# A change to a kernel

A Trainium2 kernel in Tile for eight cores. Each change is traced through the code before it is run; then its result is given, and at the end why.

## The inputs

From the reference program:

~~~python
D_MODEL = 1024
BATCH = 1
SEQ = 1024
DEPTH = 2
CHUNK = 64
SSD_HEADS = 16
SSD_HEAD_DIM = 64
SSD_INNER = SSD_HEADS * SSD_HEAD_DIM
SSD_GROUPS = 2
SSD_STATE = 128
SSD_CONV = 4
SSD_CHUNK = CHUNK
SSD_CONV_DIM = SSD_INNER + 2 * SSD_GROUPS * SSD_STATE
SGU_BLOCK = 128
SGU_GROUPS = 8
SGU_WIDTH = 1024
SGU_GROUP_DIM = SGU_WIDTH // SGU_GROUPS
EVEN_IN = SSD_INNER + SSD_CONV_DIM + SSD_HEADS + 2 * SGU_WIDTH
EVEN_MIX = SSD_INNER + SGU_WIDTH
DIFF_HEADS = 8
DIFF_HEAD_DIM = 64
DIFF_V_DIM = 2 * DIFF_HEAD_DIM
DIFF_QK = DIFF_HEADS * 2 * DIFF_HEAD_DIM
Q_BLOCK = 128
D_FF = 4 * D_MODEL
DEEPNORM_ALPHA = (2 * DEPTH) ** 0.25
DEEPNORM_BETA = (8 * DEPTH) ** -0.25
N_EVEN = (DEPTH + 1) // 2
N_ODD = DEPTH // 2
LN_EPS = 1e-5
kernel_name = 'hybrid_ssd_sgu_diffattn_deepnorm'
~~~

The reference program's inputs, by name, type and shape, before any split over the cores:

~~~text
x: bfloat16 [1, 1024, 1024]
even_w_in: bfloat16 [1, 1024, 4624]
even_conv_w: bfloat16 [1, 4, 1536]
even_conv_b: bfloat16 [1, 1536]
even_dt_bias: bfloat16 [1, 16]
even_a_log: bfloat16 [1, 16]
even_d: bfloat16 [1, 16]
even_ssd_norm_w: bfloat16 [1, 1024]
even_sgu_ln_g: bfloat16 [1, 1024]
even_sgu_ln_b: bfloat16 [1, 1024]
even_sgu_w: bfloat16 [1, 8, 128, 128]
even_sgu_b: bfloat16 [1, 8, 128]
even_w_out: bfloat16 [1, 2048, 1024]
odd_w_qkv: bfloat16 [1, 1024, 3072]
odd_lambda_q1: bfloat16 [1, 64]
odd_lambda_k1: bfloat16 [1, 64]
odd_lambda_q2: bfloat16 [1, 64]
odd_lambda_k2: bfloat16 [1, 64]
odd_subln_w: bfloat16 [1, 128]
odd_w_out: bfloat16 [1, 1024, 1024]
ln_mix_g: bfloat16 [2, 1024]
ln_mix_b: bfloat16 [2, 1024]
ln_ffn_g: bfloat16 [2, 1024]
ln_ffn_b: bfloat16 [2, 1024]
mlp_w_up: bfloat16 [2, 1024, 4096]
mlp_w_down: bfloat16 [2, 4096, 1024]
~~~

## The kernel

This version passes the check below. Parts that the changes do not touch are left out, as marked.

~~~python
import contextlib
import math
import ml_dtypes
import numpy as np
import concourse.bass as bass
import concourse.tile as tile
from concourse import mybir
from concourse.libnrt import (
    PhysicalAddress,
    get_dma_mask_from_physical,
    logical_to_physical_core_id,
)
BF = mybir.dt.bfloat16
F32 = mybir.dt.float32
ALU = mybir.AluOpType
ACT = mybir.ActivationFunctionType
AX = mybir.AxisListType
GROUPS = [list(range(8))]
P = 128
ALPHA = 4.0 ** 0.25
EPS = 1e-5
LAM_INIT = 0.8 - 0.6 * math.exp(-0.3)
def input_shard_spec():
    r = ("core_a", "core_b", "hbm")
    return {
        "even_dt_bias": (None, r),
        "even_a_log": (None, r),
        "even_d": (None, r),
        "mlp_w_up": (None, None, "hbm"),
        "mlp_w_down": (None, "hbm", None),
    }
def chip_cores(arm):
    me = arm.logical % 8
    base = arm.logical - me
    return me, [logical_to_physical_core_id(base + q, arm.node_id_4, trn_type="TRN2") for q in range(8)]
def engines_of(mask, n):
    m, got = 0, 0
    for e in range(16):
        if mask >> e & 1 and got < n:
            m |= 1 << e
            got += 1
    return m
def send_to(cc, sem, phys, mask, src, dst):
    pa = PhysicalAddress.from_phys(phys)
    return bass.RemoteDMATransfer(
        dma_engine_mask=mask, srcs=[src], dsts=[bass.Dst(dst, rid=pa.rid, pnc=pa.pnc, write_sem=sem.sem)]
    )
def alltoall_send(tc, cc, moves):
    for arm in tc.SwitchCoreId([mybir.EngineType.Pool], n=128):
        me, phys = chip_cores(arm)
        for sem, dst, src in moves:
            far = [q for q in range(8) if get_dma_mask_from_physical(phys[me], phys[q]) != 0xFFFF]
            taken, ts = 0, []
            for q in far + [q for q in range(8) if q not in far]:
                m = engines_of(get_dma_mask_from_physical(phys[me], phys[q]) & ~taken, 2)
                taken |= m
                ts.append(send_to(cc, sem, phys[q], m, src[:, q, :], dst[:, me, :]))
            cc.remote_dma_fused(ts)
    def wait():
        for sem, dst, _ in moves:
            cc.wait_inc(sem, 16, acquire=[dst])
    return wait
def alltoall(tc, cc, moves):
    alltoall_send(tc, cc, moves)()
def swap_pair(tc, cc, moves):
    for arm in tc.SwitchCoreId([mybir.EngineType.Pool], n=128):
        me, phys = chip_cores(arm)
        for sem, dst, src in moves:
            cc.remote_dma_fused([send_to(cc, sem, phys[me ^ 1], 0xFFFF, src, dst)])
    for sem, dst, _ in moves:
        cc.wait_inc(sem, 16, acquire=[dst])
def gather_first(tc, moves):
    every = [d for ds, _ in moves for d in ds]
    with tc.collective(replica_groups=GROUPS, shared_outs=every, sems=2 * len(moves)) as cc:
        for arm in tc.SwitchCoreId([mybir.EngineType.Pool], n=128):
            me, phys = chip_cores(arm)
            for i, (dsts, src) in enumerate(moves):
                m = get_dma_mask_from_physical(phys[me], phys[0])
                cc.remote_dma_fused([send_to(cc, cc.sems[2 * i + me // 4], phys[0], m, src, dsts[me])])
        for arm in tc.SwitchCoreId([mybir.EngineType.Pool], n=128):
            me, phys = chip_cores(arm)
            if me == 0:
                for i, (dsts, _) in enumerate(moves):
                    for g in range(2):
                        ranks = range(4 * g, 4 * g + 4)
                        n = sum(bin(get_dma_mask_from_physical(phys[q], phys[0])).count("1") for q in ranks)
                        cc.wait_inc(cc.sems[2 * i + g], n, acquire=[dsts[q] for q in ranks])
def bc(ap, pos, n):
    a = ap.unsqueeze(pos)
    s = list(a.shape)
    s[pos] = n
    return a.broadcast_to(s)
def kernel(tc, ins, outs):
    nc = tc.nc
# ... lines 95 to 99 left out
    w_out1 = ins["odd_w_out"][0]
    pid = nc.partition_id()
    g4 = pid // 4
    i = np.arange(128)
    cst = np.zeros((128, 4, 128), np.float32)
    cst[:, 0] = np.eye(128)
    cst[:, 1] = (i[:, None] <= i[None, :])
    cst[:, 2] = (i[:, None] > i[None, :])
    cst[:, 3] = 1.0
    cst_d = nc.inline_tensor(cst.astype(ml_dtypes.bfloat16), "cst_tab")
# ... lines 110 to 117 left out
    for h in range(8):
        d = i[None, :] - i[:, None]
        corr[h] = np.where(d > 0, -2.0 * slopes[h] * d, 0.0)
        corr[h][(i[None, :] // 64) > (i[:, None] // 64)] = -1e30
    corr_d = nc.inline_tensor(corr.astype(ml_dtypes.bfloat16), "corr_tab")
    with (
        tc.sbuf_pool(name="const", bufs=1) as cp,
        tc.sbuf_pool(name="wts", bufs=9) as wp1,
        tc.sbuf_pool(name="work", bufs=1) as sp,
        tc.sbuf_pool(name="tmp", bufs=2) as tp,
        tc.psum_pool(name="psA0", bufs=2) as pa0,
        contextlib.ExitStack() as late,
    ):
        def s2(name):
            return sp.tile([P, 8, 128], BF, name=name, tag="s2", bufs=10)
        ssd_scope = contextlib.ExitStack()
        ssp = ssd_scope.enter_context(tc.sbuf_pool(name="ssd", bufs=1))
        def load(dst, src, eng=None):
            return (eng or nc.sync).dma_start(out=dst, in_=src)
        y_rcv = sp.tile([P, 8, 128], BF, name="y_rcv")
        cc_y = contextlib.ExitStack()
        cy = cc_y.enter_context(tc.collective(replica_groups=GROUPS, sems=1, shared_outs=[y_rcv[:]]))
        pcnt = [0]
        def psA(dt=F32):
            pcnt[0] += 1
            pool = pools[pcnt[0] % len(pools)]
            return pool.tile([P, 512] if dt == F32 else [P, 1024], dt, name="psA", tag="psA")
        pbs = contextlib.ExitStack()
        pa1 = pbs.enter_context(tc.psum_pool(name="psA1", bufs=2))
        pb = pbs.enter_context(tc.psum_pool(name="psB", bufs=2))
        pools = [pa0, pa1]
        def narrow():
            pbs.close()
            pn = pbs.enter_context(tc.psum_pool(name="psN", bufs=6, reuse_waits="tile"))
            pools[:] = [pa0, pn, pn, pn]
        def psB():
            return pb.tile([P, 1024], F32, name="psB", tag="psB")
        mhalf = cp.tile([P, 1], F32, name="mhalf")
        nc.vector.memset(mhalf[:], -0.5)
        epsb = cp.tile([P, 1], F32, name="epsb")
        nc.vector.memset(epsb[:], EPS)
        last = [None]
        def mm(*a, **k):
            last[0] = nc.tensor.matmul(*a, **k)
            return last[0]
        def tr(*a, **k):
            last[0] = nc.tensor.transpose(*a, **k)
            return last[0]
        def keep_warm(n, ps=None):
            ps = ps or psA()
            order = mybir.DependencyInfo(mybir.DependencyClass.NoSync, mybir.DependencyReason.SCHED_ONLY)
            for _ in range(n):
                prev = last[0] and last[0].ins.name
                mm(ps[:], lhsT=ident, rhs=consts[:].rearrange("p a b -> p (a b)"), start=True, stop=True)
                if prev:
                    tc.add_manual_dep(last[0].ins, prev, order, reason="keep PE warm")
        def rsqrt_act(out, v, scale=1.0):
            nc.scalar.activation(out, v, ACT.Ln, bias=epsb[:], scale=scale)
            nc.scalar.activation(out, out, ACT.Exp, scale=-0.5)
        def rsqrt(v):
            nc.gpsimd.tensor_tensor(out=v, in0=v, in1=mhalf[:].broadcast_to(list(v.shape)), op=ALU.pow)
        nc.scalar.preload_act_table_set("natural_log_exp_and_others")
        consts = cp.tile([P, 4, 128], BF, name="consts")
        nc.sync.dma_start(out=consts[:], in_=cst_d[:])
        ident, tri, low, ones = (consts[:, j, :] for j in range(4))
        x_sb = [ssp.tile([P, 1024], BF, name="x_sb", tag="x_sb", bufs=4) for _ in range(8)]
        wssd = ssp.tile([P, 8, 514], BF, name="wssd", tag="wssd")
# ... lines 185 to 195 left out
        hp = cp.tile([P, 3, 2], BF, name="hp")
# ... lines 197 to 199 left out
        prm = cp.tile([P, 128], BF, name="prm")
# ... lines 201 to 206 left out
        prm2 = cp.tile([P, 128], BF, name="prm2")
        nc.gpsimd.memset(prm2[:], 0.0)
        for j, nme in enumerate(("ln_mix_g", "ln_mix_b", "ln_ffn_g", "ln_ffn_b")):
            nc.gpsimd.dma_start(
                out=prm2[16 * j : 16 * j + 16, :], in_=ins[nme][:, :].rearrange("l (j p) -> (l j) p", p=P)
            )
        nc.gpsimd.dma_start(out=prm2[64:72, :], in_=ins["even_ssd_norm_w"][0].rearrange("(j p) -> j p", p=P))
        nc.gpsimd.dma_start(out=prm2[72:73, :], in_=ins["odd_subln_w"][:, :])
        lams = cp.tile([P, 4, 64], BF, name="lams")
        for j, nme in enumerate(("q1", "k1", "q2", "k2")):
            nc.gpsimd.dma_start(out=lams[:, j, :], in_=ins[f"odd_lambda_{nme}"][0].partition_broadcast(P))
        def rowbc(ap, n, name):
            tl = cp.tile([P, n], BF, name=name)
            nc.sync.dma_start(out=tl[:], in_=ap.partition_broadcast(P))
            return tl
        def cols(w, c0):
            return w.rearrange("(k p) n -> p k n", p=P)[:, :, c0 : c0 + 512]
        def rows(w, r0):
            return w[r0 : r0 + 512, :].rearrange("(k p) n -> p k n", p=P)
        U0 = 2576
        queue = [(f"u{j}", cols(w_in, U0 + 512 * j)) for j in (2, 3, 0, 1)]
        queue += [(f"wo0_{r}", rows(w_out0, 512 * r)) for r in (2, 3, 0, 1)]
        def queue_mlp(l):
            for q in range(4):
                queue.append((f"up{l}_{q}", cols(ins["mlp_w_up"][l], 512 * q)))
            for q in range(4):
                queue.append((f"dn{l}_{q}", rows(ins["mlp_w_down"][l], 512 * q)))
        queue_mlp(0)
        for nme, c0 in (("k", 1024), ("q", 0), ("v", 2048)):
            for q in range(2):
                queue.append((f"{nme}{q}", cols(w_qkv, c0 + 512 * q)))
        queue += [(f"wo1_{r}", rows(w_out1, 512 * r)) for r in range(2)]
        queue_mlp(1)
        W, wpool = {}, {}
        def feed(pool, gate=None):
            if not queue:
                return
            nme, src = queue.pop(0)
            tl = pool.tile(list(src.shape), BF, name="wchunk", tag="wchunk")
            W[nme], wpool[nme] = tl, pool
            if gate is not None:
                nc.gpsimd.tensor_copy(out=tl[0:1, 0, 0:1], in_=gate)
            load(tl[:], src)
        def done(nme, gate=None):
            feed(wpool[nme], gate)
        xT = ssp.tile([P, 8, 1024], BF, name="xT")
        ev = [0]
        def evac(dst, src):
            ev[0] += 1
            if ev[0] % 2:
                nc.vector.tensor_copy(out=dst, in_=src)
            else:
                nc.scalar.copy(out=dst, in_=src)
        def transpose8(dst, src, split=False):
            pt = psA(BF)
            for k in range(8):
                tr(pt[:, k * 128 : (k + 1) * 128], src[:, k * 128 : (k + 1) * 128], ident)
            p3 = pt[:].rearrange("p (k t) -> p k t", k=8)
            if split:
                nc.vector.tensor_copy(out=dst[:, 0:5], in_=p3[:, 0:5])
                nc.scalar.copy(out=dst[:, 5:8], in_=p3[:, 5:8])
            else:
                evac(dst, p3)
        pre = ssp.tile([P, 3, 1027], BF, name="pre")
        nc.vector.memset(pre[:, :, 0:3], 0.0)
        xbc = ssp.tile([P, 3, 1024], BF, name="xbc")
        zs = ssp.tile([P, 1024], BF, name="zs")
        for t in range(2):
            feed(wp1)
        slg = rowbc(ins["even_sgu_ln_g"][0], 1024, "slg")
        slb = rowbc(ins["even_sgu_ln_b"][0], 1024, "slb")
        sgw = cp.tile([P, 8, 128], BF, name="sgw")
        nc.sync.dma_start(out=sgw[:], in_=ins["even_sgu_w"][0].rearrange("g t s -> t g s"))
        sgb = cp.tile([1, 8, 128], BF, name="sgb")
        nc.sync.dma_start(out=sgb[:], in_=ins["even_sgu_b"][:, :, :])
        for t in range(2):
            feed(wp1)
        for t in range(5):
            feed(wp1)
        corr_t = cp.tile([P, 128], BF, name="corr_t")
        nc.sync.dma_start(out=corr_t[:], in_=corr_d[bass.ds(pid, 1)].rearrange("o p k -> (o p) k"))
        fing = rowbc(ins["ln_ffn_g"][1], 1024, "fing")
        finb = rowbc(ins["ln_ffn_b"][1], 1024, "finb")
        dt_ps = psB()
        def in_dt(b):
            for k in range(8):
                mm(
                    dt_ps[:, b * 2 : b * 2 + 2], lhsT=xT[:, k, b * 128 : (b + 1) * 128], rhs=wssd[:, k, 512:514],
                    start=k == 0, stop=k == 7,
                )
        def in_proj(j, halves=(0, 1)):
            for half in halves:
                sl = slice(half * 512, half * 512 + 512)
                ps = psA()
                for k in range(8):
                    mm(
                        ps[:], lhsT=wssd[:, k, j * 128 : (j + 1) * 128], rhs=xT[:, k, sl], start=k == 0, stop=k == 7
                    )
                if j < 2:
                    nc.scalar.copy(out=pre[:, j, 3 + half * 512 : 515 + half * 512], in_=ps[:])
                elif j == 2:
                    nc.vector.tensor_copy(out=pre[:, j, 3 + half * 512 : 515 + half * 512], in_=ps[:])
                else:
                    nc.scalar.activation(zs[:, sl], ps[:], ACT.Silu)
        def conv_dve(j):
            acc = ssp.tile([P, 1024], F32, name="acc", tag="acc", bufs=2)
            nc.vector.tensor_scalar(
                out=acc[:], in0=pre[:, j, 0:1024], scalar1=convw[:, j, 0:1], scalar2=None, op0=ALU.mult
            )
            for q in range(1, 4):
                nc.vector.scalar_tensor_tensor(
                    out=acc[:], in0=pre[:, j, q : q + 1024], scalar=convw[:, j, q : q + 1], in1=acc[:],
                    op0=ALU.mult, op1=ALU.add,
                )
            nc.scalar.activation(xbc[:, j, :], acc[:], ACT.Silu, bias=convb[:, j : j + 1])
        def conv(j):
            for half in range(2):
                ps = psA()
                for q in range(4):
                    mm(
                        ps[:], lhsT=dgw[:, q, :], rhs=pre[:, j, half * 512 + q : half * 512 + q + 512],
                        start=q == 0, stop=q == 3,
                    )
                nc.scalar.activation(
                    xbc[:, j, half * 512 : half * 512 + 512], ps[:], ACT.Silu, bias=convb[:, j : j + 1]
                )
        with tc.manual_schedule(engines={mybir.EngineType.PE}):
            for half in range(2):
                for b in range(half * 4, half * 4 + 4):
                    transpose8(xT[:, :, b * 128 : (b + 1) * 128], x_sb[b], True)
                if half == 0:
                    in_proj(0, (0,))
                for b in range(half * 4, half * 4 + 4):
                    in_dt(b)
            in_proj(0, (1,))
        pcol = cp.tile([P, 16], F32, name="pcol")
        pt = psA(BF)
        tr(pt[:, 0:128], prm[:], ident)
        nc.vector.tensor_copy(out=pcol[:], in_=pt[:, 0:16])
        convw = pcol[:, 0:12].rearrange("p (j q) -> p j q", q=4)
        convb = pcol[:, 12:15]
        alph = cp.tile([P, 128], BF, name="alph")
        nc.vector.tensor_scalar(out=alph[:], in0=ident, scalar1=ALPHA, scalar2=None, op0=ALU.mult)
        dgw = cp.tile([P, 4, 128], BF, name="dgw")
        for j in (2,):
            for q in range(4):
                nc.vector.tensor_scalar(
                    out=dgw[:, q, :], in0=ident, scalar1=convw[:, j, q : q + 1], scalar2=None, op0=ALU.mult
                )
        dgd = cp.tile([P, 128], BF, name="dgd")
        nc.gpsimd.tensor_tensor(out=dgd[0:64, :], in0=ident[0:64, :], in1=hp[0:64, 2, 0:1].broadcast_to([64, 128]), op=ALU.mult)
        nc.gpsimd.tensor_tensor(out=dgd[64:128, :], in0=ident[64:128, :], in1=hp[64:128, 2, 1:2].broadcast_to([64, 128]), op=ALU.mult)
        dtr = cp.tile([P, 8, 2], F32, name="dtr")
        nc.vector.tensor_tensor(
            out=dtr[:], in0=dt_ps[:, 0:16].rearrange("p (c h) -> p c h", h=2), in1=bc(hp[:, 0, :], 1, 8), op=ALU.add
        )
        sp1 = cp.tile([P, 16], F32, name="sp1")
        dtr2 = dtr[:].rearrange("p c h -> p (c h)")
        nc.vector.tensor_scalar(out=sp1[:], in0=dtr2, scalar1=-1.0, scalar2=None, op0=ALU.mult)
        nc.vector.tensor_tensor(out=sp1[:], in0=sp1[:], in1=dtr2, op=ALU.min)
        nc.scalar.activation(sp1[:], sp1[:], ACT.Exp)
        nc.scalar.activation(sp1[:], sp1[:], ACT.Ln, bias=1.0)
        dt = cp.tile([P, 16], F32, name="dt")
        nc.vector.scalar_tensor_tensor(out=dt[:], in0=dtr2, scalar=0.0, in1=sp1[:], op0=ALU.max, op1=ALU.add)
        av = cp.tile([P, 2], F32, name="av")
        nc.scalar.activation(av[:], hp[:, 1, :], ACT.Exp)
        lp = cp.tile([P, 2, 64], F32, name="lp")
        nc.gpsimd.tensor_tensor(out=lp[:], in0=lams[:, 0::2, :], in1=lams[:, 1::2, :], op=ALU.mult)
        ls = cp.tile([P, 2], F32, name="ls")
        nc.vector.tensor_reduce(out=ls[:], in_=lp[:], axis=AX.X, op=ALU.add)
        nlam = cp.tile([P, 1], F32, name="nlam")
        nc.scalar.activation(ls[:], ls[:], ACT.Exp)
        da = cp.tile([P, 16], F32, name="da")
# ... lines 380 to 383 left out
        R2 = [ssp.tile([P, 2, 4, 128], BF, name="R2", tag="x_sb", bufs=4) for _ in range(4)]
        for e in range(16):
            Rh, Rl = R2[e // 4][:, 0, e % 4, :], R2[e // 4][:, 1, e % 4, :]
            nc.vector.tensor_scalar(out=Rh, in0=tri, scalar1=da[:, e : e + 1], scalar2=None, op0=ALU.mult)
            nc.vector.scalar_tensor_tensor(
                out=Rl, in0=tri, scalar=da[:, e : e + 1], in1=Rh, op0=ALU.mult, op1=ALU.subtract
            )
        in_proj(1)
        DT = ssp.tile([P, 16, 128], BF, name="DT")
        EA = ssp.tile([P, 16, 128], BF, name="EA")
        eend = cp.tile([P, 16], F32, name="eend")
        for q in range(4):
            for lhs, dst in ((low, DT), (ones, EA)):
                ps = psA()
                mm(ps[:], lhsT=lhs, rhs=R2[q][:, 0], start=True, stop=False)
                mm(ps[:], lhsT=lhs, rhs=R2[q][:, 1], start=False, stop=True)
                p3 = ps[:].rearrange("p (c t) -> p c t", t=128)
                nc.scalar.activation(dst[:, q * 4 : q * 4 + 4, :], p3, ACT.Exp)
                if dst is EA:
                    nc.scalar.activation(eend[:, q * 4 : q * 4 + 4], p3[:, :, 127], ACT.Exp)
        in_proj(2)
        for j in range(2):
            conv_dve(j)
        conv(2)
        in_proj(3)
        nc.vector.tensor_scalar(
            out=nlam[:], in0=ls[:, 1:2], scalar1=ls[:, 0:1], scalar2=-LAM_INIT, op0=ALU.subtract, op1=ALU.add
        )
        pcol2 = cp.tile([P, 80], F32, name="pcol2")
        pt = psA(BF)
        tr(pt[:, 0:128], prm2[:], ident)
        nc.vector.tensor_copy(out=pcol2[:], in_=pt[:, 0:80])
        nwf = pcol2[:, 64:72]
        subc = cp.tile([P, 1], F32, name="subc")
        nc.vector.tensor_scalar(out=subc[:], in0=pcol2[:, 72:73], scalar1=1.0 - LAM_INIT, scalar2=None, op0=ALU.mult)
        def lncols(which, l):
            o = 32 * which + 8 * l
            return pcol2[:, o : o + 8], pcol2[:, o + 16 : o + 24]
        xoT = s2("xoT")
        nc.vector.tensor_copy(out=xoT[:], in_=xT[:, :, bass.ds(pid * 128, 128)])
        pt = psA(BF)
        for c in range(8):
            tr(pt[:, c * 128 : (c + 1) * 128], xbc[:, 0, c * 128 : (c + 1) * 128], ident)
        xdt = ssp.tile([P, 16, 64], BF, name="xdt", tag="x_sb", bufs=4)
        nc.vector.tensor_tensor(
            out=xdt[:], in0=pt[:].rearrange("p (c d) -> p c d", d=64), in1=bc(dt[:], 2, 64), op=ALU.mult
        )
        xw = ssp.tile([P, 16, 64], BF, name="xw", tag="x_sb", bufs=4)
        nc.vector.tensor_tensor(out=xw[:], in0=xdt[:], in1=bc(DT[:, :, 127], 2, 64), op=ALU.mult)
        Bt = ssp.tile([P, 8, 128], BF, name="Bt", tag="x_sb", bufs=4)
        pt = psA(BF)
        for c in range(8):
            tr(pt[:, c * 128 : (c + 1) * 128], xbc[:, 1, c * 128 : (c + 1) * 128], ident)
        evac(Bt[:], pt[:].rearrange("p (c n) -> p c n", n=128))
        cbm = ssp.tile([P, 8, 128], BF, name="cbm", tag="x_sb", bufs=4)
        cb_ps = psB()
        for c in range(8):
            cs = slice(c * 128, (c + 1) * 128)
            mm(cb_ps[:, cs], lhsT=xbc[:, 1, cs], rhs=xbc[:, 2, cs], start=True, stop=True)
        nc.vector.tensor_tensor(
            out=cbm[:], in0=cb_ps[:].rearrange("p (c t) -> p c t", t=128), in1=bc(tri, 1, 8), op=ALU.mult
        )
        MT = ssp.tile([P, 8, 2, 128], BF, name="MT")
        CE = ssp.tile([P, 8, 2, 128], BF, name="CE")
        c_v = xbc[:, 2, :].rearrange("p (c t) -> p c t", t=128)
        DT4 = DT[:].rearrange("p (c h) t -> p c h t", h=2)
        EA4 = EA[:].rearrange("p (c h) t -> p c h t", h=2)
        for h in range(2):
            nc.vector.tensor_tensor(out=MT[:, :, h, :], in0=cbm[:], in1=DT4[:, :, h, :], op=ALU.mult)
            nc.gpsimd.tensor_tensor(out=CE[:, :, h, :], in0=c_v, in1=EA4[:, :, h, :], op=ALU.mult)
        s_ps = psB()
        for c in range(7):
            mm(
                s_ps[:, c * 128 : (c + 1) * 128], lhsT=Bt[:, c, :],
                rhs=xw[:, 2 * c : 2 * c + 2, :].rearrange("p h d -> p (h d)"), start=True, stop=True,
            )
        st = ssp.tile([P, 16, 64], F32, name="st", tag="acc", bufs=2)
        nc.vector.tensor_copy(out=st[:, 0:2, :], in_=s_ps[:, 0:128].rearrange("p (h d) -> p h d", d=64))
        for c in range(1, 7):
            for h in range(2):
                e = 2 * c + h
                nc.vector.scalar_tensor_tensor(
                    out=st[:, e, :], in0=st[:, e - 2, :], scalar=eend[:, e : e + 1],
                    in1=s_ps[:, e * 64 : (e + 1) * 64], op0=ALU.mult, op1=ALU.add,
                )
        prev = ssp.tile([P, 14, 64], BF, name="prev")
        nc.vector.tensor_copy(out=prev[:], in_=st[:, 0:14, :])
        vf = [tp.tile([P, 512], F32, name=f"vf{q}", tag=f"mixed{q}", bufs=1) for q in range(2)]
        for q in range(2):
            ps = psA()
            for k in range(8):
                mm(ps[:], lhsT=xoT[:, k, :], rhs=W[f"u{2 + q}"][:, k, :], start=k == 0, stop=k == 7)
            nc.scalar.activation(vf[q][:], ps[:], ACT.Gelu)
        def ln_stats(src, act=True):
            stt = tp.tile([P, len(src), 6], F32, name="lnst", tag=f"lnst{len(src)}", bufs=1)
            for q, ap in enumerate(src):
                nc.vector.bn_stats(out=stt[:, q, :], in_=ap)
            mv = tp.tile([P, 2], F32, name="lnmv", tag="lnmv")
            nc.vector.bn_aggr(out=mv[:], in_=stt[:].rearrange("p a b -> p (a b)"))
            rs = tp.tile([P, 1], F32, name="lnrs", tag="lnrs")
            if act:
                rsqrt_act(rs[:], mv[:, 1:2])
            else:
                nc.gpsimd.tensor_scalar(out=rs[:], in0=mv[:, 1:2], scalar1=EPS, scalar2=None, op0=ALU.add)
                rsqrt(rs[:])
            return mv, rs
        def ln_nb(mv, rs):
            nb = tp.tile([P, 2], F32, name="lnnb", tag="lnnb")
            nc.vector.tensor_scalar(out=nb[:, 1:2], in0=mv[:, 0:1], scalar1=-1.0, scalar2=None, op0=ALU.mult)
            nc.scalar.mul(nb[:, 0:1], nb[:, 1:2], rs[:])
            return nb[:, 0:1]
        def ln_T(src, which, l, dst):
            g, b = lncols(which, l)
            mv, rs = ln_stats(src)
            xh = tp.tile([P, 1024], BF, name="lnxh", tag="lnxh")
            nb = ln_nb(mv, rs)
            c0, pieces = 0, []
            for ap in src:
                n = ap.shape[1]
                step = 256 if c0 == 0 else n
# ... lines 504 to 527 left out
        HALVES = ((0, 512), (512, 512))
        PIECES = ((0, 512), (512, 256), (768, 256))
        def add_resid(ps, hT, c0, n):
            for k in range(c0 // 128, (c0 + n) // 128):
                mm(
                    ps[:, k * 128 - c0 : (k + 1) * 128 - c0], lhsT=hT[:, k, :], rhs=alph[:], start=False, stop=False,
                    skip_group_check=True,
                )
        def proj(parts, hT=None, spans=HALVES):
            out_ = []
            for c0, n in spans:
                ps = psA()[:, 0:n]
                for q, (lt, w) in enumerate(parts):
                    mm(
                        ps, lhsT=lt, rhs=w[:, c0 : c0 + n], start=q == 0,
                        stop=q == len(parts) - 1, skip_group_check=True,
                    )
                    if q == 0 and hT is not None:
                        add_resid(ps, hT, c0, n)
                out_.append(ps)
            return out_
        vb = sp.tile([P, 1024], BF, name="vb", tag="s2", bufs=10)
        mv, rs = ln_stats([vf[0][:], vf[1][:]], False)
        for q in range(2):
            nc.vector.tensor_scalar(
# ... lines 553 to 559 left out
        nc.vector.memset(wT[64:128, :, 0:64], 0.0)
        y_snd = s2("y_snd")
        y_ps = psB()
        for half in range(2):
            sl = slice(half * 512, half * 512 + 512)
            mm(
                y_ps[:, sl], lhsT=dgd[:], rhs=xbc[:, 0, sl], start=True, stop=False, skip_group_check=True
            )
            for c in range(half * 4, half * 4 + 4):
                cs = slice(c * 128, (c + 1) * 128)
                for h in range(2):
                    o = y_ps[h * 64 : (h + 1) * 64, cs]
                    mm(
                        o, lhsT=xdt[:, 2 * c + h, :], rhs=MT[:, c, h, :], start=False, stop=c == 0,
                        skip_group_check=True,
                    )
                    if c:
                        mm(
                            o, lhsT=prev[:, 2 * c - 2 + h, :], rhs=CE[:, c, h, :], start=False, stop=True,
                            skip_group_check=True,
                        )
            nc.vector.tensor_tensor(
                out=y_snd[:, half * 4 : half * 4 + 4, :], in0=y_ps[:, sl].rearrange("p (c t) -> p c t", t=128),
                in1=zs[:, sl].rearrange("p (c t) -> p c t", t=128), op=ALU.mult,
            )
        y_wait = alltoall_send(tc, cy, [(cy.sems[0], y_rcv[:], y_snd[:])])
        with tc.manual_schedule(engines={mybir.EngineType.Activation}):
            uT = s2("uT")
            for q in range(2):
                ps = psA()
                for j in range(4):
                    for k in range(8):
# ... lines 592 to 599 left out
        y_wait()
        cc_y.close()
        for q in (2, 3, 0, 1):
            done(f"u{q}", y_rcv[0:1, 0, 0:1])
        ssd_scope.close()
        lq = late.enter_context(tc.sbuf_pool(name="late", bufs=1, reuse_waits="tile"))
        wp2 = late.enter_context(tc.sbuf_pool(name="wts2", bufs=3, reuse_waits="tile"))
        rcv = {nme: lq.tile([P, 8, 128], BF, name=f"rcv_{nme}") for nme in ("k", "q", "o")}
        va = lq.tile([P, 8, 132], BF, name="rcv_v")
        nc.gpsimd.memset(va[:, :, 128:129], 1.0)
        hp2 = [lq.tile([P, 2, 8, 128], BF, name=f"hp2_{l}") for l in range(2)]
        f_rcv = [lq.tile([P, 1024], BF, name=f"f_rcv{l}") for l in range(2)]
        cc_late = contextlib.ExitStack()
        cc = cc_late.enter_context(
            tc.collective(
                replica_groups=GROUPS, sems=8,
                shared_outs=[t[:] for t in rcv.values()] + [va[:, :, 0:128]] + [t[:, 1] for t in hp2] + [t[:] for t in f_rcv],
            )
        )
        sem = dict(zip(("v", "k", "q", "o", "h0", "h1", "f0", "f1"), cc.sems))
# ... lines 620 to 636 left out
        mixed = [tp.tile([P, 512], F32, name=f"mixed{n}", tag=f"mixed{n}", bufs=1) for n in range(2)]
# ... lines 638 to 653 left out
        rr = cp.tile([P, 2], F32, name="rr")
# ... lines 655 to 662 left out
        part = tp.tile([P, 512], F32, name="part", tag="rl")
# ... lines 664 to 671 left out
        def mlp(l, gated):
# ... lines 673 to 681 left out
            aT = lq.tile([P, 16, 2, 128], BF, name=f"aT{l}", tag="aT")
            def up(ps, q, slots):
                for j in range(2):
                    f = 2 * q + j
                    for k in range(8):
                        mm(
                            ps[:, j * 256 + slots.start * 128 : j * 256 + slots.stop * 128],
                            lhsT=W[f"up{l}_{f // 4}"][:, k, (f % 4) * 128 : (f % 4 + 1) * 128],
                            rhs=h2t[:, slots, k, :], start=k == 0, stop=k == 7,
                        )
# ... lines 692 to 694 left out
            for q in range(8):
# ... lines 696 to 701 left out
                rl = tp.tile([P, 512], F32, name="rl", tag="rl")
# ... lines 703 to 706 left out
            f_snd = sp.tile([P, 1024], BF, name="f_snd", tag="s2", bufs=10)
# ... lines 708 to 738 left out
        def augmented():
            for m in range(2):
                aug = 64 - m * 64
                qt = lq.tile([P, 1024], BF, name=f"qa{m}")
                kt = lq.tile([P, 1024], BF, name=f"ka{m}")
# ... lines 744 to 753 left out
        ps = mlp(0, [f"wo0_{r}" for r in (2, 3, 0, 1)])
# ... lines 755 to 791 left out
        pbs.close()
        pb = pbs.enter_context(tc.psum_pool(name="psS", bufs=2, reuse_waits="tile"))
        po = pbs.enter_context(tc.psum_pool(name="psO", bufs=1, reuse_waits="tile"))
        pm = pbs.enter_context(tc.psum_pool(name="psM", bufs=1, reuse_waits="tile"))
        units = [(blk, m) for blk in (7, 1, 6, 2, 5, 3, 4, 0) for m in range(2)]
        nmx, PTs, ops, ofs = {}, {}, {}, {}
        def scores(u):
            blk, m = u
            ps = psB()
            n, d = (blk + 1) * 128, blk * 128
            qs = slice(d, n)
            for c0 in range(0, d, 512):
                c1 = min(d, c0 + 512)
                mm(ps[:, c0:c1], lhsT=qa[m][:, qs], rhs=ka[m][:, c0:c1], start=True, stop=True)
            mm(ps[:, d:n], lhsT=qa[m][:, qs], rhs=ka[m][:, d:n], start=True, stop=False)
            mm(ps[:, d:n], lhsT=ident, rhs=corr_t[:], start=False, stop=True)
            nm = nmx[u] = tp.tile([P, 1], BF, name="nm", tag="nm", bufs=4)
            nc.vector.tensor_reduce(out=nm[:], in_=ps[:, 0:n], axis=AX.X, op=ALU.max, negate=True)
        def max_row(u):
            blk, m = u
            row = slice(64 - m * 64, 65 - m * 64)
            ps = pm.tile([P, 512], F32, name="psM", tag="psM")
            mm(ps[row, 0:128], lhsT=nmx.pop(u)[:], rhs=ident, start=True, stop=True)
            dst = qa[m][row, blk * 128 : (blk + 1) * 128]
            nc.vector.tensor_copy(out=dst, in_=ps[row, 0:128])
        def probs(u):
            blk, m = u
            qs = slice(blk * 128, (blk + 1) * 128)
            PT = PTs[u] = lq.tile([P, 8, 128], BF, name="PT", tag="PT", bufs=4)
            for c0 in range(0, blk + 1, 4):
                cn = min(4, blk + 1 - c0)
                ps = pa0.tile([P, 512], F32, name="psA", tag="psA")
# ... lines 824 to 834 left out
        def attend(u):
            blk, m = u
            if m == 0:
# ... lines 838 to 842 left out
                else:
                    ops[blk] = po.tile([P, 512], F32, name="psO", tag="psO")[:, 0:258]
            PT = PTs.pop(u)
# ... lines 846 to 851 left out
        def combine(blk):
            i = blk < 4
            if not i:
                o2s["o2"] = tp.tile([P, 2, 258], F32, name="o2", tag="o2")
# ... lines 856 to 863 left out
            r1 = tp.tile([P, 2, 2], F32, name="r1", tag="r1", bufs=4)
# ... lines 865 to 867 left out
            o1 = tp.tile([P, 2, 128], F32, name="o1", tag="o1")
            osq = tp.tile([P, 128], F32, name="osq", tag="osq")
            ss = tp.tile([P, 2], F32, name="ss", tag="ss", bufs=4)
# ... lines 871 to 880 left out
            for b, k in enumerate((o2s["blk"], blk)):
                on = tp.tile([P, 128], BF, name="on", tag="on", bufs=5)
# ... lines 883 to 886 left out
        def turn(*runs):
            if len(ofs) == 4:
                pt = pb.tile([P, 2048], BF, name="psB", tag="psB")
            else:
                pt = pm.tile([P, 1024], BF, name="psM", tag="psM")
# ... lines 892 to 901 left out
        for t in range(len(units) + 8):
            with tc.manual_schedule(engines={mybir.EngineType.PE}):
# ... lines 904 to 915 left out
                if t == 20:
                    turn((5,), (3,))
                    keep_warm(4, pa0.tile([P, 512], F32, name="psA", tag="psA"))
# ... lines 919 to 924 left out
        ps = proj([(o_rcv[:, j, :], W[f"wo1_{j // 4}"][:, j % 4, :]) for j in range(8)], hT, PIECES)
        keep_warm(7)
        ln_T(ps, 0, 1, hp2[1][:, 0])
        ps = mlp(1, ["wo1_0", "wo1_1"])
        mv, rs = ln_stats(ps)
        nb = ln_nb(mv, rs)
        h4 = [sp.tile([P, 512], BF, name=f"h4_{n}") for n in range(2)]
        fx = tp.tile([P, 512], F32, name="fx", tag="mixed0", bufs=1)
        fxb = sp.tile([P, 512], BF, name="fxb")
# ... lines 934 to 947 left out
        fin = [wp1.tile([P, 8, 512], BF, name="wchunk", tag="wchunk") for _ in range(2)]
# ... lines 949 to 958 left out
~~~

## The check

Each version is built for the chip and then run in the instruction-level simulator with its race detector on. The run must end, and the outputs must be finite and agree with the reference within bounds. A version can fail by a data race, a semaphore race, a deadlock, NaN or inf, wrong values, a read of memory that it has not written, or a refusal by the build. The simulator fills memory that was never written with NaN and refuses most reads of bytes that still belong to an earlier tile. Tile gives a tile its slot at its first write; tiles of one tag take their slots in the order in which the code first writes them, while other ready work may be reordered; a deadlock over slots is found when the kernel is built.

## Change 1, to the kernel above

~~~diff
--- before.py
+++ after.py
@@ -62,6 +62,18 @@
     return wait
 def alltoall(tc, cc, moves):
     alltoall_send(tc, cc, moves)()
+def allgather4_send(tc, cc, sem, dst, src):
+    for arm in tc.SwitchCoreId([mybir.EngineType.Pool], n=128):
+        me, phys = chip_cores(arm)
+        ranks = range(me // 4 * 4, me // 4 * 4 + 4)
+        masks = {q: get_dma_mask_from_physical(phys[me], phys[q]) for q in ranks}
+        taken, ts = 0, []
+        for q in sorted(ranks, key=lambda q: bin(masks[q]).count("1")):
+            m = engines_of(masks[q] & ~taken, 4)
+            taken |= m
+            ts.append(send_to(cc, sem, phys[q], m, src, dst[:, me % 4]))
+        cc.remote_dma_fused(ts)
+    cc.wait_inc(sem, 16, acquire=[dst])
 def swap_pair(tc, cc, moves):
     for arm in tc.SwitchCoreId([mybir.EngineType.Pool], n=128):
         me, phys = chip_cores(arm)
@@ -135,8 +147,9 @@
         def load(dst, src, eng=None):
             return (eng or nc.sync).dma_start(out=dst, in_=src)
         y_rcv = sp.tile([P, 8, 128], BF, name="y_rcv")
+        bc_rcv = ssp.tile([P, 4, 2, 256], BF, name="bc_rcv")
         cc_y = contextlib.ExitStack()
-        cy = cc_y.enter_context(tc.collective(replica_groups=GROUPS, sems=1, shared_outs=[y_rcv[:]]))
+        cy = cc_y.enter_context(tc.collective(replica_groups=GROUPS, sems=2, shared_outs=[y_rcv[:], bc_rcv[:]]))
         pcnt = [0]
         def psA(dt=F32):
             pcnt[0] += 1
@@ -249,7 +262,9 @@
             load(tl[:], src)
         def done(nme, gate=None):
             feed(wpool[nme], gate)
-        xT = ssp.tile([P, 8, 1024], BF, name="xT")
+        xTp = ssp.tile([P, 8, 1028], BF, name="xTp")
+        nc.vector.memset(xTp[:, :, 0:4], 0.0)
+        xT = xTp[:, :, 4:1028]
         ev = [0]
         def evac(dst, src):
             ev[0] += 1
@@ -267,22 +282,20 @@
                 nc.scalar.copy(out=dst[:, 5:8], in_=p3[:, 5:8])
             else:
                 evac(dst, p3)
-        pre = ssp.tile([P, 3, 1027], BF, name="pre")
-        nc.vector.memset(pre[:, :, 0:3], 0.0)
-        xbc = ssp.tile([P, 3, 1024], BF, name="xbc")
+        pre = ssp.tile([P, 1027], BF, name="pre")
+        nc.vector.memset(pre[:, 0:3], 0.0)
+        xc = ssp.tile([P, 1024], BF, name="xc")
+        xq = ssp.tile([P, 8, 260], BF, name="xq")
+        preq = ssp.tile([P, 2, 260], BF, name="preq")
+        bc_snd = ssp.tile([P, 2, 256], BF, name="bc_snd")
         zs = ssp.tile([P, 1024], BF, name="zs")
-        for t in range(2):
-            feed(wp1)
+        feed(wp1)
         slg = rowbc(ins["even_sgu_ln_g"][0], 1024, "slg")
         slb = rowbc(ins["even_sgu_ln_b"][0], 1024, "slb")
         sgw = cp.tile([P, 8, 128], BF, name="sgw")
         nc.sync.dma_start(out=sgw[:], in_=ins["even_sgu_w"][0].rearrange("g t s -> t g s"))
         sgb = cp.tile([1, 8, 128], BF, name="sgb")
         nc.sync.dma_start(out=sgb[:], in_=ins["even_sgu_b"][:, :, :])
-        for t in range(2):
-            feed(wp1)
-        for t in range(5):
-            feed(wp1)
         corr_t = cp.tile([P, 128], BF, name="corr_t")
         nc.sync.dma_start(out=corr_t[:], in_=corr_d[bass.ds(pid, 1)].rearrange("o p k -> (o p) k"))
         fing = rowbc(ins["ln_ffn_g"][1], 1024, "fing")
@@ -302,34 +315,41 @@
                     mm(
                         ps[:], lhsT=wssd[:, k, j * 128 : (j + 1) * 128], rhs=xT[:, k, sl], start=k == 0, stop=k == 7
                     )
-                if j < 2:
-                    nc.scalar.copy(out=pre[:, j, 3 + half * 512 : 515 + half * 512], in_=ps[:])
-                elif j == 2:
-                    nc.vector.tensor_copy(out=pre[:, j, 3 + half * 512 : 515 + half * 512], in_=ps[:])
+                if j == 0:
+                    nc.scalar.copy(out=pre[:, 3 + half * 512 : 515 + half * 512], in_=ps[:])
                 else:
                     nc.scalar.activation(zs[:, sl], ps[:], ACT.Silu)
-        def conv_dve(j):
+        def conv_x():
             acc = ssp.tile([P, 1024], F32, name="acc", tag="acc", bufs=2)
-            nc.vector.tensor_scalar(
-                out=acc[:], in0=pre[:, j, 0:1024], scalar1=convw[:, j, 0:1], scalar2=None, op0=ALU.mult
-            )
+            nc.vector.tensor_scalar(out=acc[:], in0=pre[:, 0:1024], scalar1=convw[:, 0, 0:1], scalar2=None, op0=ALU.mult)
             for q in range(1, 4):
                 nc.vector.scalar_tensor_tensor(
-                    out=acc[:], in0=pre[:, j, q : q + 1024], scalar=convw[:, j, q : q + 1], in1=acc[:],
+                    out=acc[:], in0=pre[:, q : q + 1024], scalar=convw[:, 0, q : q + 1], in1=acc[:],
                     op0=ALU.mult, op1=ALU.add,
                 )
-            nc.scalar.activation(xbc[:, j, :], acc[:], ACT.Silu, bias=convb[:, j : j + 1])
-        def conv(j):
-            for half in range(2):
+            nc.scalar.activation(xc[:], acc[:], ACT.Silu, bias=convb[:, 0:1])
+        def in_proj_bc():
+            for j in range(2):
+                ps = psA()
+                for k in range(8):
+                    mm(
+                        ps[:, 0:260], lhsT=wssd[:, k, (j + 1) * 128 : (j + 2) * 128], rhs=xq[:, k, :],
+                        start=k == 0, stop=k == 7,
+                    )
+                if j:
+                    nc.scalar.copy(out=preq[:, j, :], in_=ps[:, 0:260])
+                else:
+                    nc.vector.tensor_copy(out=preq[:, j, :], in_=ps[:, 0:260])
+        def conv_bc():
+            for j in range(2):
                 ps = psA()
                 for q in range(4):
-                    mm(
-                        ps[:], lhsT=dgw[:, q, :], rhs=pre[:, j, half * 512 + q : half * 512 + q + 512],
-                        start=q == 0, stop=q == 3,
-                    )
-                nc.scalar.activation(
-                    xbc[:, j, half * 512 : half * 512 + 512], ps[:], ACT.Silu, bias=convb[:, j : j + 1]
-                )
+                    mm(ps[:, 0:256], lhsT=dgw[:, j, q, :], rhs=preq[:, j, q + 1 : q + 257], start=q == 0, stop=q == 3)
+                nc.scalar.activation(bc_snd[:, j, :], ps[:, 0:256], ACT.Silu, bias=convb[:, j + 1 : j + 2])
+        def b_of(c):
+            return bc_rcv[:, c // 2, 0, (c % 2) * 128 : (c % 2 + 1) * 128]
+        def c_of(c):
+            return bc_rcv[:, c // 2, 1, (c % 2) * 128 : (c % 2 + 1) * 128]
         with tc.manual_schedule(engines={mybir.EngineType.PE}):
             for half in range(2):
                 for b in range(half * 4, half * 4 + 4):
@@ -338,21 +358,27 @@
                     in_proj(0, (0,))
                 for b in range(half * 4, half * 4 + 4):
                     in_dt(b)
+            pcol = cp.tile([P, 16], F32, name="pcol")
+            pt = psA(BF)
+            tr(pt[:, 0:128], prm[:], ident)
             in_proj(0, (1,))
-        pcol = cp.tile([P, 16], F32, name="pcol")
-        pt = psA(BF)
-        tr(pt[:, 0:128], prm[:], ident)
         nc.vector.tensor_copy(out=pcol[:], in_=pt[:, 0:16])
         convw = pcol[:, 0:12].rearrange("p (j q) -> p j q", q=4)
         convb = pcol[:, 12:15]
+        nc.vector.tensor_copy(out=xq[:], in_=xTp[:, :, bass.ds((pid % 4) * 256, 260)])
+        dgw = ssp.tile([P, 2, 4, 128], BF, name="dgw")
+        for j in range(2):
+            for q in range(4):
+                nc.vector.tensor_scalar(
+                    out=dgw[:, j, q, :], in0=ident, scalar1=convw[:, j + 1, q : q + 1], scalar2=None, op0=ALU.mult
+                )
+        in_proj_bc()
+        conv_bc()
+        allgather4_send(tc, cy, cy.sems[1], bc_rcv[:], bc_snd[:])
+        for t in range(8):
+            feed(wp1, bc_rcv[0:1, 0, 0, 0:1])
         alph = cp.tile([P, 128], BF, name="alph")
         nc.vector.tensor_scalar(out=alph[:], in0=ident, scalar1=ALPHA, scalar2=None, op0=ALU.mult)
-        dgw = cp.tile([P, 4, 128], BF, name="dgw")
-        for j in (2,):
-            for q in range(4):
-                nc.vector.tensor_scalar(
-                    out=dgw[:, q, :], in0=ident, scalar1=convw[:, j, q : q + 1], scalar2=None, op0=ALU.mult
-                )
         dgd = cp.tile([P, 128], BF, name="dgd")
         nc.gpsimd.tensor_tensor(out=dgd[0:64, :], in0=ident[0:64, :], in1=hp[0:64, 2, 0:1].broadcast_to([64, 128]), op=ALU.mult)
         nc.gpsimd.tensor_tensor(out=dgd[64:128, :], in0=ident[64:128, :], in1=hp[64:128, 2, 1:2].broadcast_to([64, 128]), op=ALU.mult)
@@ -388,7 +414,6 @@
             nc.vector.scalar_tensor_tensor(
                 out=Rl, in0=tri, scalar=da[:, e : e + 1], in1=Rh, op0=ALU.mult, op1=ALU.subtract
             )
-        in_proj(1)
         DT = ssp.tile([P, 16, 128], BF, name="DT")
         EA = ssp.tile([P, 16, 128], BF, name="EA")
         eend = cp.tile([P, 16], F32, name="eend")
@@ -401,10 +426,7 @@
                 nc.scalar.activation(dst[:, q * 4 : q * 4 + 4, :], p3, ACT.Exp)
                 if dst is EA:
                     nc.scalar.activation(eend[:, q * 4 : q * 4 + 4], p3[:, :, 127], ACT.Exp)
-        in_proj(2)
-        for j in range(2):
-            conv_dve(j)
-        conv(2)
+        conv_x()
         in_proj(3)
         nc.vector.tensor_scalar(
             out=nlam[:], in0=ls[:, 1:2], scalar1=ls[:, 0:1], scalar2=-LAM_INIT, op0=ALU.subtract, op1=ALU.add
@@ -423,7 +445,7 @@
         nc.vector.tensor_copy(out=xoT[:], in_=xT[:, :, bass.ds(pid * 128, 128)])
         pt = psA(BF)
         for c in range(8):
-            tr(pt[:, c * 128 : (c + 1) * 128], xbc[:, 0, c * 128 : (c + 1) * 128], ident)
+            tr(pt[:, c * 128 : (c + 1) * 128], xc[:, c * 128 : (c + 1) * 128], ident)
         xdt = ssp.tile([P, 16, 64], BF, name="xdt", tag="x_sb", bufs=4)
         nc.vector.tensor_tensor(
             out=xdt[:], in0=pt[:].rearrange("p (c d) -> p c d", d=64), in1=bc(dt[:], 2, 64), op=ALU.mult
@@ -433,24 +455,26 @@
         Bt = ssp.tile([P, 8, 128], BF, name="Bt", tag="x_sb", bufs=4)
         pt = psA(BF)
         for c in range(8):
-            tr(pt[:, c * 128 : (c + 1) * 128], xbc[:, 1, c * 128 : (c + 1) * 128], ident)
+            tr(pt[:, c * 128 : (c + 1) * 128], b_of(c), ident)
         evac(Bt[:], pt[:].rearrange("p (c n) -> p c n", n=128))
         cbm = ssp.tile([P, 8, 128], BF, name="cbm", tag="x_sb", bufs=4)
         cb_ps = psB()
         for c in range(8):
             cs = slice(c * 128, (c + 1) * 128)
-            mm(cb_ps[:, cs], lhsT=xbc[:, 1, cs], rhs=xbc[:, 2, cs], start=True, stop=True)
+            mm(cb_ps[:, cs], lhsT=b_of(c), rhs=c_of(c), start=True, stop=True)
         nc.vector.tensor_tensor(
             out=cbm[:], in0=cb_ps[:].rearrange("p (c t) -> p c t", t=128), in1=bc(tri, 1, 8), op=ALU.mult
         )
         MT = ssp.tile([P, 8, 2, 128], BF, name="MT")
         CE = ssp.tile([P, 8, 2, 128], BF, name="CE")
-        c_v = xbc[:, 2, :].rearrange("p (c t) -> p c t", t=128)
+        c_v = bc_rcv[:, :, 1, :].rearrange("p q (a t) -> p q a t", t=128)
+        EA5 = EA[:].rearrange("p (q a h) t -> p q a h t", a=2, h=2)
         DT4 = DT[:].rearrange("p (c h) t -> p c h t", h=2)
-        EA4 = EA[:].rearrange("p (c h) t -> p c h t", h=2)
         for h in range(2):
             nc.vector.tensor_tensor(out=MT[:, :, h, :], in0=cbm[:], in1=DT4[:, :, h, :], op=ALU.mult)
-            nc.gpsimd.tensor_tensor(out=CE[:, :, h, :], in0=c_v, in1=EA4[:, :, h, :], op=ALU.mult)
+            nc.gpsimd.tensor_tensor(
+                out=CE[:, :, h, :].rearrange("p (q a) t -> p q a t", a=2), in0=c_v, in1=EA5[:, :, :, h, :], op=ALU.mult
+            )
         s_ps = psB()
         for c in range(7):
             mm(
@@ -563,7 +587,7 @@
         for half in range(2):
             sl = slice(half * 512, half * 512 + 512)
             mm(
-                y_ps[:, sl], lhsT=dgd[:], rhs=xbc[:, 0, sl], start=True, stop=False, skip_group_check=True
+                y_ps[:, sl], lhsT=dgd[:], rhs=xc[:, sl], start=True, stop=False, skip_group_check=True
             )
             for c in range(half * 4, half * 4 + 4):
                 cs = slice(c * 128, (c + 1) * 128)
~~~

### Trace

1. The diff, hunk by hunk.
- `allgather4_send`: new Pool send and wait on one semaphore, four ranks, expected count 16.
- `bc_rcv` [P,4,2,256] BF in pool `ssd`; `cy` takes `sems=2` and a second shared output.
- `xT` becomes a view of `xTp` [P,8,1028], with four zero columns in front.
- `pre` and `xc` shrink to one plane; `xq`, `preq`, `bc_snd` are new in `ssd`; the first feed count drops from nine to one.
- `in_proj`, `conv_x`, `in_proj_bc`, `conv_bc`, `b_of`, `c_of`: B and C are computed for one quarter of the tokens.
- The `prm` transpose enters the manual PE block; `xq` copy, `dgw` [P,2,4,128] in `ssd`, gather, and eight gated feeds follow.
- `in_proj(1)`, `in_proj(2)`, `conv(2)` go; readers of `xbc` move to `xc` and `bc_rcv`.

2. Do the quarter indices give the same convolution? `xTp` column i holds token i-4. For `pid % 4` = 0 the slice is columns 0..259, tokens -4..255, with zeros from the memset. For 2 it starts at 512, tokens 508..767. For 3 it is 768..1027, which ends exactly at 1028. Tap q reads `preq[:, j, q + 1 : q + 257]`, so output 0 reads token t0-3+q. The old `pre` had three zeros in front and read from `q` for B and from `half * 512 + q` for C, the same tokens. A projection of zero is zero. The weights are `wssd` columns 128..255 and 256..383, convolution rows 1 and 2, biases 1 and 2. The index check closes.

3. Does the gather place the quarters correctly? Rank me sends `bc_snd` to `dst[:, me % 4]`, shape [P,2,256] on both sides. Chunk c is read at quarter `c // 2`, half `c % 2`; c=0 gives (0,0), c=5 gives (2,1), c=7 gives (3,1). Two SSD groups over eight cores make four cores per group, matching `me // 4`. The layout is closed by `b_of` and `c_of`.

4. Is 16 the right count? Each sender chooses four engines per target with `engines_of(masks[q] & ~taken, 4)`, taking narrow masks first, and four senders give 4 × 4 = 16. The self transfer is one of the four. The mask values are not printed, so enough disjoint engines cannot be proved; the narrowest-first order supports it. Semaphore `cy.sems[1]` has only this use and `cy.sems[0]` only the y exchange, so their counts do not mix.

5. Can the wait deadlock across cores? On Pool the send precedes `cc.wait_inc(sem, 16, acquire=[dst])`. The send depends on `bc_snd`, then `preq`, `xq`, `xTp`, `wssd` and `prm`; none depends on the received data. The gated feeds read `bc_rcv[0:1, 0, 0, 0:1]` only after the acquire. Feeds total 1 + 8 = 9, equal to the nine slots, so none needs a release. The order of `queue` is unchanged and `u2` is loaded without a gate. No cycle appears.

6. PSUM turns: half 0 takes calls 1 to 4, `in_proj(0, (0,))` 5, half 1 calls 6 to 9, `pt` 10, `in_proj(0, (1,))` 11. Calls 10 and 11 come from `pa0` and `pa1`. PE therefore does not wait on the copy of `pt` after the block. Calls 12 to 15 serve the B and C work and alternate again. Widths 260 and 256 in F32 fit a bank of 512.

7. Operand checks. `CE` on GpSimd reads and writes SBUF only. Its views are [P,4,2,128]: `c_v` steps 512, 128, 1; EA5 splits 16 as (4,2,2); the output view splits a regular step. The partition stays dim 0. `preq` starts at odd elements, which element alignment for two bytes permits. All bytes of `xq`, `preq`, `bc_snd` and the four planes of `bc_rcv` are written before their readers. `acc` has two uses, `conv_x` and `st`, within two buffers.

8. Space: does `ssd` still fit? Old `ssd`, in bytes per partition padded to 32: x_sb 8192, wssd 8224, xT 16384, pre 6176, xbc 6144, zs 2048, acc 8192, DT, EA, MT, CE 16384, prev 1792, in all 73536. New: x_sb 8192, wssd 8224, bc_rcv 4096, xTp 16448, pre 2080, xc 2048, xq 4160, preq 1056, bc_snd 1024, zs 2048, acc 8192, dgw 2048, the four 16384, prev 1792, in all 77792. Growth in `ssd` is 4256, while `const` loses the old `dgw`, 1024. The net is 3232.

9. Total of the other pools open at that time. `wts`: 9 × 8192 = 73728. `work`: s2 20480, y_rcv 2048, h4 2048, fxb 1024, in all 25600. `tmp`: mixed 4096, lnst 160, lnmv, lnrs, lnnb 192, lnxh 4096, rl 4096, nm 128, o2 4160, r1 128, o1 2048, osq 1024, ss 128, on 1280, in all 21536. `const`, from the printed tiles: 17600 before, 16576 after.
The old total is 17600 + 21536 + 25600 + 73728 + 73536 = 212000. The new one is 16576 + 21536 + 25600 + 73728 + 77792 = 215232.

10. Against the limit: the Trainium skill (SBUF — State Buffer) gives 224 KiB active less a 16 KiB descriptor scratch, about 208 KiB. The old version has 992 bytes left; the new one is 2240 over. Could the late tiles (`o2`, `o1`, `on`, `h4`, `fxb`) use space that `ssd` gives back? Their pools `work` and `tmp` open before `ssd` and close after it, with slots counted per tag, so their reservation lies under `ssd`. The late pools replace only `ssd`. Omitted lines could only add to the sum. If the pools reserved lazily, the sum at this time would be smaller; that remains the doubt.

11. Weighing. Indices, semaphore counts, writers and PSUM turns close, apart from the unprinted engine masks. The one finding is the space total, found at build and hence met before any run: 215232 bytes against about 208 KiB, on every schedule. The forecast is a refusal by the build for lack of SBUF, with moderate certainty because of how reservation is timed. If it fits, the riskiest new access is the read of `bc_rcv`, ordered by the acquire in `cc.wait_inc`.

Verdict before the run: the build refuses it (chance of passing: 36 in 100).

### Result

The version was refused by the build.

~~~text
ValueError: Not enough space for pool "ssd" with 75.96875 kb per partition, max_allocated=0 in MemoryType.SB. There was 73.625 kb per partition left
Pool allocated at kernel.py:146
~~~

## Trying a fix

Steps 8 to 10 found it: pool "ssd" needs 75.96875 kb, their 77792 bytes, against 73.625 kb left, 2400 bytes short. The repair must free that much; `xq`, dead after `in_proj_bc()`, can share the two `acc` slots, saving most in one line.

~~~diff
--- before.py
+++ after.py
@@ -286,5 +286,5 @@
         nc.vector.memset(pre[:, 0:3], 0.0)
         xc = ssp.tile([P, 1024], BF, name="xc")
-        xq = ssp.tile([P, 8, 260], BF, name="xq")
+        xq = ssp.tile([P, 8, 260], BF, name="xq", tag="acc", bufs=2)
         preq = ssp.tile([P, 2, 260], BF, name="preq")
         bc_snd = ssp.tile([P, 2, 256], BF, name="bc_snd")
~~~

The private 4160 bytes go and two slots grow from 4096 to 4160, so `ssd` falls to 73760 bytes, 1632 below the 75392 left. First writes run `xq`, `acc`, `st`; `st` takes the slot of `xq`, whose readers in `in_proj_bc()` need nothing from `st`, so no cycle arises. Mixed dtypes under one tag match `psA`. The remaining risk is a fault in the gather or its gated feeds that the space refusal hid, such as engine masks too narrow for the count of 16. Chance of passing: 80 in 100.

The patched version passed the check.

The run confirms that `ssd` now fits and, in the simulator only since the patched version was not run on a chip, that the count of 16 is reached. The patch cures the fault and gives up only a private buffer for `xq`. "saving most" is loose: it saves 4160 - 128 = 4032. "`st` takes the slot of `xq`" is not certain: it may get either. Tag `x_sb` for `dgw` and `bc_snd` would free 3072, untested.

## Why change 1 failed

A pool must fit in what the pools already open leave; the rule comes from the message. Before the change `ssd` needed 73536 bytes where 74368 were left, and this margin of 832 protected these lines. `work` and `tmp` open before `ssd` and stay open past `ssd_scope.close()`, so their space cannot be lent to it. Sharing adds no order between `xq` and `st`: `st` follows the gather through `Bt` and `s_ps`, and the gather needs `xq` read. Should `st` get the slot of `acc` instead, it already follows the reader of `acc` through `xc`, `xdt`, `xw` and `s_ps`.

On a chip. The build refuses this version, so no program exists and nothing reaches a chip.

The trace in hindsight. Steps 8 to 10 decided it, and step 8's pool sum is exact. Step 10 says "2240 over" and "992 bytes left"; by the message these are 2400 and 832. The missing 160 bytes are not in the printed tiles; step 10 took the skill's "about 208 KiB" as exact.

Step 1's "new Pool send and wait" is false: `cc.wait_inc` here executes nothing on Pool and holds this core's later accesses to `dst`. Step 5 places the same wait on Pool; what the count holds there is a reader of `bc_rcv`, such as the `tensor_copy` of a gated feed.

The result settles the doubt over lazy reservation. The refusal leaves the engine masks of step 4 open, but the patched version keeps the gather unchanged and passed, so in the simulator the count is reached.

To carry over. When a change adds tiles to an SBUF pool, add up that pool with 32-byte padding and every other pool open at the same time, since a pool that closes later lends nothing. A tile can share the slots of another tag of its own pool, given with the same `bufs`, where no tile of that tag must wait for a slot whose last accesses depend on it in turn.
